# A change to a kernel

A Trainium2 kernel in Tile. Each change is traced through the code before it is run; then its result is given, and at the end why.

## The inputs

From the reference program:

~~~python
D_MODEL = 1024
BATCH = 1
SEQ = 512
DEPTH = 1
GRID_W = 64
HEAD_DIM = 64
N_Q_HEADS = 8
N_KV_HEADS = 2
Q_PER_KV = N_Q_HEADS // N_KV_HEADS
ATTN_WIDTH = N_Q_HEADS * HEAD_DIM
KV_WIDTH = N_KV_HEADS * HEAD_DIM
Q_BLOCK = 128
ROPE_THETA = 10000.0
AXIAL_DIM = HEAD_DIM // 2
SSD_D_INNER = D_MODEL
SSD_HEADDIM = 64
SSD_HEADS = SSD_D_INNER // SSD_HEADDIM
SSD_GROUPS = 2
SSD_HEADS_PER_GROUP = SSD_HEADS // SSD_GROUPS
SSD_STATE = 128
CONV_K = 5
CHUNK = 128
CONV_CH = SSD_D_INNER + 2 * SSD_GROUPS * SSD_STATE
N_BRANCH = 2
D_FF = ((8 * D_MODEL // 3 + 255) // 256) * 256
EPS = 1e-6
IN_SPLITS = (ATTN_WIDTH, KV_WIDTH, KV_WIDTH, SSD_D_INNER, CONV_CH, 2 * SSD_HEADS, N_BRANCH * D_MODEL)
D_IN_PROJ = sum(IN_SPLITS)
kernel_name = "hybrid_gqa_ssd_gated_sandwich_block"
_drawn_inputs = setup_inputs
def setup_inputs(seed: int = 0) -> dict:
    key = jax.random.key(seed)
    ks = jax.random.split(key, 24)
    L = DEPTH
    nrm = lambda k, shape, fan_in: jax.random.normal(k, shape, jnp.float32) * fan_in ** -0.5
    gain = lambda k, shape: 1.0 + 0.05 * jax.random.normal(k, shape, jnp.float32)
    dt0 = jnp.exp(jax.random.uniform(ks[6], (2, L, SSD_HEADS), jnp.float32, math.log(1e-3), math.log(1e-1)))
    dt_bias = dt0 + jnp.log(-jnp.expm1(-dt0))
    a_log = jnp.log(jax.random.uniform(ks[7], (2, L, SSD_HEADS), jnp.float32, 1.0, 16.0))
    return {
        "x": jax.random.normal(ks[0], (BATCH, SEQ, D_MODEL), jnp.float32),
        "w_in": nrm(ks[1], (L, D_MODEL, D_IN_PROJ), D_MODEL),
        "q_norm": gain(ks[2], (L, HEAD_DIM)),
        "k_norm": gain(ks[3], (L, HEAD_DIM)),
        "conv_w": nrm(ks[4], (L, CONV_K, CONV_CH), CONV_K),
        "conv_b": 0.02 * jax.random.normal(ks[5], (L, CONV_CH), jnp.float32),
        "dt_bias_f": dt_bias[0],
        "dt_bias_b": dt_bias[1],
        "a_log_f": a_log[0],
        "a_log_b": a_log[1],
        "d_skip": 1.0 + 0.1 * jax.random.normal(ks[8], (L, SSD_HEADS), jnp.float32),
        "ssd_norm": gain(ks[9], (L, SSD_D_INNER)),
        "w_attn_proj": nrm(ks[10], (L, ATTN_WIDTH, D_MODEL), ATTN_WIDTH),
        "w_ssd_proj": nrm(ks[11], (L, SSD_D_INNER, D_MODEL), SSD_D_INNER),
        "w_out": nrm(ks[12], (L, D_MODEL, D_MODEL), D_MODEL),
        "norm1_pre": gain(ks[13], (L, D_MODEL)),
        "norm1_post": gain(ks[14], (L, D_MODEL)),
        "norm2_pre": gain(ks[15], (L, D_MODEL)),
        "norm2_post": gain(ks[16], (L, D_MODEL)),
        "w_gate_up": nrm(ks[17], (L, D_MODEL, 2 * D_FF), D_MODEL),
        "w_down": nrm(ks[18], (L, D_FF, D_MODEL), D_FF),
    }
def setup_inputs(seed=0):
    import zlib
    import numpy as np
    out = dict(_drawn_inputs(seed))
    spreads = {}
    factors = {'q_norm': 8.0, 'k_norm': 8.0, 'conv_b': 2.845}
    for name, (base, spread) in spreads.items():
        noise = np.random.default_rng([zlib.crc32(name.encode()), seed]).standard_normal(out[name].shape)
        drawn = base * np.exp(spread * noise) if base else spread * noise
        out[name] = __import__('jax').numpy.asarray(drawn.astype(out[name].dtype))
    for name, factor in factors.items():
        out[name] = (out[name] * factor).astype(out[name].dtype)
    return out
~~~

## The kernel

This version passes the check below. Parts that the changes do not touch are left out, as marked.

~~~python
import numpy as np
from contextlib import ExitStack
from itertools import chain
import concourse.bass as bass
import concourse.tile as tile
from concourse import mybir
F32 = mybir.dt.float32
F32R = mybir.dt.float32r
BF16 = mybir.dt.bfloat16
I32 = mybir.dt.int32
U32 = mybir.dt.uint32
AF = mybir.ActivationFunctionType
ALU = mybir.AluOpType
AX = mybir.AxisListType
PSUM = bass.MemoryType.PSUM
DRAM = bass.MemoryType.DRAM
P = 128
D = 1024
S = 512
NT = S // P
KD = D // P
HD = 64
NQ = 8
NKV = 2
DFF = 2816
NF = DFF // P
EPS = 1e-6
NG = 2
XBH = 4
KVH = (0, 1, 3)
RBK = (5, 2)
RK = 5
XAT = (0, 0, 2, 4, 6, 8, 8, 8, 8)
WARM = 9
AHEAD = 2
C_TRIF, C_TRIB, C_ID, C_DEL, C_END = 0, 128, 256, 384, 392
R_DTB, R_AL, R_D, R_QK, R_END = 0, 32, 64, 80, 336
PAIRS = 8
NPLAIN = 3
class Halves:
    def __init__(self, tiles):
        self.tiles = tiles
    def __getitem__(self, at):
        p, c = at
        i = c.start // 512
        return self.tiles[i][p, c.start - 512 * i : c.stop - 512 * i]
class Block:
    def __init__(self, ctx, tc, a, out):
        self.tc, self.nc, self.a, self.out = tc, tc.nc, a, out
        self.V, self.A, self.G, self.T = tc.nc.vector, tc.nc.scalar, tc.nc.gpsimd, tc.nc.tensor
        pool = lambda name, bufs, **kw: ctx.enter_context(tc.tile_pool(name=name, bufs=bufs, **kw))
        self.cp = pool("cp", 1)
        self.tp = pool("tp", 6)
        self.wp = pool("wp", 3)
        self.mp = pool("mp", 1)
        self.ap = None
        self.early = ExitStack()
        self.bp = self.early.enter_context(tc.tile_pool(name="bp", bufs=4))
        self.sp = self.early.enter_context(tc.tile_pool(name="sp", bufs=1))
        self.pp = pool("pp", 2, space=PSUM)
        self.dp = pool("dp", 1, space=DRAM)
        self.n = 0
        self.wseq, self.wraw, self.wready = self.weights(), [], []
    def nm(self, s):
        self.n += 1
        return f"{s}_{self.n}"
    SLOTS = {"x": 14, "z": 8, "q": 15, "t": 17, "e": 17, "a": 4}
    def slot(self, tag, shape, dt=F32, name="s"):
        pool = {"t": self.mp, "a": self.ap}.get(tag, self.sp)
        return pool.tile([P] + list(shape), dt, tag=tag, name=self.nm(name), bufs=self.SLOTS[tag])
    def const(self, shape, dt=F32, name="c"):
        n = self.nm(name)
        return self.cp.tile(list(shape), dt, tag=n, name=n)
    def tiny(self, n, name="t", dt=F32):
        return self.tp.tile([P, 16], dt, tag=name, name=self.nm(name))[:, :n]
    def ps(self, tag):
        return self.pp.tile([P, 512], F32, tag=tag, name=self.nm(tag))
    def load(self, dst, src):
        self.nc.sync.dma_start(dst, src)
    def weights(self):
        a = self.a
        for k0, kn in ((0, 3), (3, 3), (6, 2)):
            yield a["w_kv"][:, k0 : k0 + kn, :], kn * 288, "d" if k0 == 6 else "v"
        for j in range(12):
            yield a["w_xbc"][j], 1024, "g" if j < 3 else "d"
        for n in range(2):
            for i in range(4):
                yield a["w_z"][n, i], 1024, "gv"[n]
        for j in range(2 * KD):
            yield a["w_g"][j], 1024, "v" if j < 2 else "d"
        for j in range(KD):
            yield a["w_ap"][j], 512, "g"
        for j in range(KD):
            yield a["w_sp"][j], 1024, "g"
        for j in range(KD):
            yield a["w_o"][j], 1024, "gggggvvv"[j]
    def wload(self):
        c = next(self.wseq, None)
        if c is not None:
            src, n, lo = c
            raw = self.wp.tile([P, 1024], F32, tag="raw", name=self.nm("raw"))
            self.load(raw[:, :n], src)
            self.wraw.append((raw, n, lo, src))
    def wnext(self, ahead=AHEAD):
        while len(self.wready) <= ahead and self.presplit():
            pass
        return self.wready.pop(0)
    def presplit(self):
        if not self.wraw:
            self.wload()
        if not self.wraw:
            return False
        raw, n, lo, src = self.wraw.pop(0)
        e = self.V if lo == "v" else self.G
        h, l = (self.wp.tile([P, 1024], F32R, tag=s, name=self.nm(s), bufs=4) for s in ("whi", "wlo"))
        self.A.copy(h[:, :n], raw[:, :n])
        if lo == "d":
            self.A.mul(l[:, :n], raw[:, :n], -1.0)
            self.G.dma_start(l[:, :n], src, accum_op=ALU.add)
        else:
            e.tensor_tensor(l[:, :n], raw[:, :n], h[:, :n].bitcast(F32), ALU.subtract)
        self.wready.append((h, l))
        return True
    def square_sum(self, dst, src, scale=1.0):
        j = self.tp.tile([P, 512], BF16, tag="junk", name=self.nm("junk"), bufs=1)
        self.A.activation(j, src, AF.Square, scale=scale, accum_out=dst)
    def row_rstd(self, ss, dst, sqrt=False):
        V = self.V
        s2 = ss.rearrange("p (t i) -> p t i", i=2)
        v = self.tiny(NT, "rv")
        V.tensor_tensor(v, s2[:, :, 0], s2[:, :, 1], ALU.add)
        V.tensor_scalar(v, v, 1.0 / D, EPS, ALU.mult, ALU.add)
        V.tensor_copy(dst, self.rsqrt(v, NT, sqrt))
        diag = self.slot("t", [NT, P], name="diag")
        V.tensor_tensor(diag, self.ident.unsqueeze(1).to_broadcast([P, NT, P]), dst.unsqueeze(2).to_broadcast([P, NT, P]), ALU.mult)
        return diag.rearrange("p t s -> p (t s)")
    def spread(self, diag, bank, tag):
        p = self.ps(bank)
        self.T.matmul(p, self.ones, diag, start=True, stop=True)
        row = self.slot(tag, [S], name="row")
        self.A.copy(row, p)
        return row
    def mm3(self, o, lh, ll, rh, rl, first, last):
        self.T.matmul(o, ll, rh, start=first, stop=False)
        self.T.matmul(o, lh, rl, start=False, stop=False)
        self.last_mm = self.T.matmul(o, lh, rh, start=False, stop=last)
    def hilo(self, hi, lo, src):
        self.last_hi = self.A.copy(hi, src)
        self.last_lo = self.V.tensor_tensor(lo, src, hi.bitcast(F32), ALU.subtract)
    def rsqrt(self, v, n, sqrt=False):
        V = self.V
        nv, y, t = (self.tiny(n, s) for s in ("rn", "ry", "rt"))
        V.tensor_scalar(nv, v, -0.5, None, ALU.mult)
        if sqrt:
            self.last_sqrt = self.A.activation(t, v, AF.Sqrt)
            V.reciprocal(y, t)
        return self.newton(v, nv, y, t, 1 if sqrt else 3)
    def newton(self, v, nv, y, t, steps):
        V = self.V
# ... lines 160 to 163 left out
        for _ in range(steps):
            if v.shape[-1] == 1:
                V.tensor_scalar(t, y, y, nv, ALU.mult, ALU.mult)
            else:
                V.tensor_tensor(t, y, y, ALU.mult)
                V.tensor_tensor(t, t, nv, ALU.mult)
            V.scalar_tensor_tensor(y, t, 1.5, y, ALU.add, ALU.mult)
        return y
    def rms_cols(self, halves, sqrt=False, scale=1.0):
        V, A = self.V, self.A
        ss = self.tiny(2, "ss")
        for i, h in enumerate(halves):
            self.square_sum(ss[:, i : i + 1], h, scale)
            if i == 0:
                V.tensor_scalar(ss[:, 0:1], ss[:, 0:1], 1.0 / D, EPS, ALU.mult, ALU.add)
        v = self.tiny(1, "rv")
        V.tensor_scalar(v, ss[:, 1:2], 1.0 / D, ss[:, 0:1], ALU.mult, ALU.add)
        return self.rsqrt(v, 1, sqrt)
    def gain(self, name, tag):
        g = []
        for i in range(2):
            t = self.slot(tag, [512], name="gn")
            self.load(t, self.a[name][i * 512 : i * 512 + 512].partition_broadcast(P))
            g.append(t)
        return g
    def setup(self):
# ... lines 190 to 193 left out
        raws = [self.wp.tile([P, 1024], F32, tag="raw", name=self.nm("raw")) for _ in range(3)]
        raws.append(Halves([self.slot("q", [512], name="raw") for _ in range(2)]))
        wh, wl = ([self.wp.tile([P, 1024], F32R, tag=n, name=self.nm(n), bufs=4) for _ in range(4)] for n in ("whi", "wlo"))
# ... lines 197 to 200 left out
        for k in range(KD):
            xT.append(self.slot("t", [S], name="xT"))
            self.load(xT[k], a["xT"][k * P : k * P + P])
            if k == 0:
                self.load(gcol, a["norm1_pre"])
            self.load(half(raws, k), a["w_q"][k // 2, :, k % 2 * 512 : k % 2 * 512 + 512])
            if k == 4:
                self.load(self.ident, a["cst"][:, C_ID : C_ID + P])
            for t, i in xs[XAT[k] : XAT[k + 1]]:
                self.load(x[t][i], a["x"][t * P : t * P + P, i * 512 : i * 512 + 512])
        for _ in range(3):
            self.wload()
# ... lines 213 to 216 left out
        with self.tc.manual_schedule(engines=engines):
# ... lines 218 to 223 left out
            for k in range(KD):
# ... lines 225 to 228 left out
                V.scalar_tensor_tensor(xl[k], xT[k], gcol[:, k : k + 1], xh[k].bitcast(F32), ALU.mult, ALU.subtract)
                last = (V if k < 1 else G).tensor_tensor(half(wl, k), half(raws, k), half(wh, k).bitcast(F32), ALU.subtract)
                for t, i in xs[XAT[k] : XAT[k + 1]]:
                    self.square_sum(ss[:, 2 * t + i : 2 * t + i + 1], x[t][i])
# ... lines 233 to 235 left out
            for k in range(KD):
                for t in range(NT):
                    tok = slice(t * P, t * P + P)
                    self.mm3(pq[t], xh[k][:, tok], xl[k][:, tok], half(wh, k), half(wl, k), k == 0, k == KD - 1)
                    if (k, t) == RBK:
                        T.matmul(rb, self.ones, diag, start=True, stop=True)
        self.hT = [[self.bp.tile([P, 4, S], F32R, tag="b8", name=self.nm("hT")) for _ in range(2)] for _ in range(2)]
# ... lines 243 to 254 left out
        with self.tc.issue_after(self.last_hi.ins):
            for t in range(NT):
                A.mul(q[t], pq[t], self.rstd[:, t : t + 1])
        self.load(cst[:, 0:C_ID], a["cst"][:, 0:C_ID])
        self.load(cst[:, C_DEL:C_END], a["cst"][:, C_DEL:C_END])
        self.identr = self.const([P, P], F32R, "identr")
        with self.tc.issue_after(last.ins):
            G.tensor_copy(self.identr, self.ident)
        self.rows = self.const([P, R_END], name="rows")
        self.load(self.rows, a["rows"].partition_broadcast(P))
        self.gssd = self.const([P, KD], name="gssd")
        self.load(self.gssd, a["ssd_norm"])
        self.cw = self.const([P, 12, 6], name="cw")
        self.load(self.cw, a["conv"])
        hr = self.slot("t", [4, 40], name="hr")
        self.hr = [hr[:, i] for i in range(4)]
# ... lines 271 to 273 left out
    def hk(self, T2, k, sl=slice(0, S)):
        return T2[0][k // 4][:, k % 4, sl], T2[1][k // 4][:, k % 4, sl]
    def rope_tables(self):
        V = self.V
        tab = self.slot("t", [2, NT, HD], name="tab")
        self.load(tab, self.a["rope"])
        cos, sin = tab[:, 0], tab[:, 1]
        gq = self.rows[:, R_QK : R_QK + 256].rearrange("p (i d) -> p i d", i=4)
# ... lines 282 to 288 left out
    def head_squares(self, src, i):
        sq = self.slot("t", [512], name="sq")
        self.A.activation(sq, src, AF.Square)
        self.V.tensor_reduce(self.hr[0][:, 8 * i : 8 * i + 8], self.hv(sq), AX.X, ALU.add)
    def head_rstd(self):
        ss, nv, y, t = self.hr
        self.V.tensor_scalar(ss, ss, 1.0 / HD, EPS, ALU.mult, ALU.add)
        self.V.tensor_scalar(nv, ss, -0.5, None, ALU.mult)
        self.newton(ss, nv, y, t, 3)
        self.hr = y
    def head_rope(self, src, cos, sin, nh):
        n = nh * HD
        h3 = lambda z: z.rearrange("p (h d) -> p h d", h=nh)
        v5 = lambda z: z.rearrange("p (h e b d) -> p h e b d", h=nh, e=2, b=2)
        b1, b2 = self.slot("t", [n], name="b1"), self.slot("t", [n], name="b2")
        for b in range(2):
            self.G.tensor_tensor(v5(b2)[:, :, :, b], v5(src)[:, :, :, 1 - b], sin(b), ALU.mult)
        self.V.tensor_tensor(h3(b1), h3(src), cos, ALU.mult)
        return b1, b2
    def head_norm(self, b1, b2, nh, r, e):
        h = b1.rearrange("p (h d) -> p h d", h=nh)
        self.V.tensor_tensor(b1, b1, b2, ALU.add)
        e.tensor_tensor(h, h, r.unsqueeze(2).to_broadcast([P, nh, HD]), ALU.mult)
        return h
    def trr(self, dst, src):
        self.T.transpose(dst.bitcast(F32R), src, self.identr)
    def qrope(self, q, t):
        tab = self.rs[:, 0, t].rearrange("p (e b d) -> p e b d", e=2, b=2)
        bb = self.head_rope(q, self.rc[:, 0, t].unsqueeze(1).to_broadcast([P, NQ, HD]),
                            lambda b: tab[:, :, b].unsqueeze(1).to_broadcast([P, NQ, 2, 16]), NQ)
        yield
        r = self.head_norm(*bb, NQ, self.hr[:, 8 * t : 8 * t + 8], self.G)
        yield
        for i in range(2):
            st = self.slot("t", [4, 2, HD], F32R, "stq")
            self.hilo(st[:, :, 0], st[:, :, 1], r[:, 4 * i : 4 * i + 4])
            self.stq[t].append(st)
        yield
    def q_transposed(self, h):
        p = self.ps("sb")
        for t in range(NT):
            self.trr(p[:, t * P : t * P + P], self.stq[t][h // 4][:, h % 4].rearrange("p e d -> p (e d)"))
        qT = self.slot("q", [S], F32R, "qT")
        (self.A.copy if h % 2 else self.V.tensor_copy)(qT, p)
        self.qT.append(qT)
    def kvproj(self):
# ... lines 335 to 341 left out
        self.vt = self.cp.tile([P, NT, NKV * HD], F32, tag="vt", name=self.nm("vt"))
# ... lines 343 to 345 left out
        for k in range(KD):
            for t, pk in enumerate(pks):
                hh, hl = self.hk(self.hT, k, slice(t * P, t * P + P))
                self.mm3(pk[:, :288], hh, hl, *w[k], k == 0, k == KD - 1)
        for t, pk in enumerate(pks):
            A.copy(kk[:, t], pk[:, :128])
# ... lines 352 to 354 left out
    def krope(self, kk):
        V, A = self.V, self.A
# ... lines 357 to 372 left out
    def k_transposed(self, half):
        for e in range(2):
            p = self.ps("sb")
            for i in range(4):
                self.trr(p[:, i * P : i * P + P], self.stk[half][e][:, i].rearrange("p e d -> p (e d)"))
            p4 = p.rearrange("p (t g s) -> p t g s", t=2, g=2)
            for g in range(NKV):
                dst = self.kT[g][e][:, half * 256 : half * 256 + 256].rearrange("p (t s) -> p t s", t=2)
                self.A.copy(dst, p4[:, :, g])
    def decays(self):
        V, A, T = self.V, self.A, self.T
        new = lambda name: self.const([P, NT, 32], name=name)
        packs = []
        def tmp(name):
            i = len(packs) % 4
            if i == 0:
                packs.append(self.slot("t", [4, NT, 32], name="dk"))
            else:
                packs.append(packs[-1])
            return packs[-1][:, i]
# ... lines 393 to 406 left out
        V.tensor_tensor(ln, ln, m, ALU.add)
        self.dt = dt = new("dt")
        V.scalar_tensor_tensor(dt, x, 0.0, ln, ALU.max, ALU.add)
        ea = self.rows[:, R_AL : R_AL + 32]
# ... lines 411 to 429 left out
        V.tensor_copy(f2(tot), p[:, 128:256])
        self.ecs, self.dec, self.wst = new("ecs"), new("dec"), new("wst")
        A.activation(self.ecs, fg, AF.Exp)
        A.activation(self.dec, tot, AF.Exp)
# ... lines 434 to 445 left out
        self.lT, self.rT = (self.cp.tile([P, NT, P], F32R, tag=n, name=self.nm(n)) for n in ("lT", "rT"))
# ... lines 447 to 453 left out
    def xbc(self, qs, kk, z):
# ... lines 455 to 458 left out
        def heads():
            self.head_squares(kk.rearrange("p t d -> p (t d)"), NT)
            self.head_rstd()
# ... lines 462 to 473 left out
        def silu():
            self.last_silu = A.activation(u[-1], u[-1], AF.Silu)
            if len(u) > 8:
                (self.BT if len(u) < 11 else self.CT).append(u[-1])
        engines = {getattr(mybir.EngineType, n) for n in ("PE", "Activation", "DVE", "Pool")}
        with self.tc.manual_schedule(engines=engines):
            for j in range(12):
# ... lines 481 to 487 left out
                for f in second:
                    f()
                un = self.slot("z" if j < 8 else "x", [S], name="u")
                A.activation(un, p, AF.Identity, bias=self.cw[:, j, 5:6], scale=self.cw[:, j, 2:3])
                if u:
# ... lines 493 to 506 left out
    def x_transposed(self, half, u, c):
        p = self.ps("sa")
        for i in range(4):
            self.T.transpose(p[:, i * P : i * P + P], u[4 * half + i][:, c * P : c * P + P], self.ident)
        self.A.copy(self.xs[c][half], p)
    def b_transposed(self, u):
        p = self.ps("sa")
        for c in range(NT):
            self.T.transpose(p[:, c * P : c * P + P], u[:, c * P : c * P + P], self.ident)
        b = self.slot("x", [NT, P], name="Bt")
        self.A.copy(b, p.rearrange("p (c n) -> p c n", c=NT))
        self.Bt.append(b)
    def chan_major(self, p, wh, wl, hT, sl=slice(0, S), ks=range(KD), first=True, last=True):
        ks = list(ks)
        for k in ks:
            hh, hl = self.hk(hT, k, sl)
            c = slice(k * P, k * P + P)
            self.mm3(p[:, sl], wh[:, c], wl[:, c], hh, hl, first and k == ks[0], last and k == ks[-1])
    def zproj(self):
        self.z = [[None, None] for _ in range(NT)]
        for n in range(2):
            w = [self.wnext(3 - i) for i in range(4)]
            for t in range(NT):
                p = self.ps("mm")
                for k in range(KD):
                    hh, hl = self.hk(self.hT, k, slice(t * P, t * P + P))
                    wh, wl = w[k // 2]
                    c = slice((k % 2) * 512, (k % 2) * 512 + 512)
                    self.mm3(p, hh, hl, wh[:, c], wl[:, c], k == 0, k == KD - 1)
                    if k == 3:
                        yield 2.6
# ... lines 538 to 541 left out
    def softmax_rows(self, h):
        V, A, T = self.V, self.A, self.T
# ... lines 544 to 560 left out
    def transpose_probs(self, prs):
        pt = []
        for k in range(NT):
            pp = self.ps("sb")
            for t in range(NT):
                self.T.transpose(pp[:, t * P : t * P + P], prs[t][:, k * P : k * P + P], self.ident)
            d = self.slot("t", [S], name="pt")
            (self.A.copy if k % 2 else self.V.tensor_copy)(d, pp)
            pt.append(d)
        return pt
# ... lines 571 to 593 left out
    def attn_proj(self):
        self.at = []
        for j in range(KD):
            wh, wl = self.wnext()
            p = self.ps("mm")
            for k in range(4):
                c = slice(k * P, k * P + P)
                self.mm3(p, wh[:, c], wl[:, c], *self.aT[k], k == 0, k == 3)
            at = self.slot("t", [S], name="at")
            self.A.copy(at, p)
            self.at.append(at)
    def spill(self, p):
        st = self.tp.tile([P, S], F32, tag="spill", name=self.nm("spill"), bufs=2)
        self.A.copy(st, p)
        n = self.nm("spd")
        d = self.dp.tile([P, S], F32, tag=n, name=n)
        self.load(d, st)
        return d
    def gates(self, js):
        for j in js:
            wh, wl = self.wnext()
            p = self.ps("mm")
            self.chan_major(p, wh, wl, self.hT)
            self.g_d[j] = self.spill(p)
            yield 5.2
    @staticmethod
    def hv(t):
        return t.rearrange("p (h d) -> p h d", h=8)
    def bch(self, t, c, d, g):
        return t[:, c, d * 16 + g * 8 : d * 16 + g * 8 + 8].unsqueeze(2).to_broadcast([P, 8, HD])
    def step(self, H, c, d, g):
        xw = self.slot("t", [512], name="xw")
        self.V.tensor_tensor(self.hv(xw), self.hv(self.xs[c][g]), self.bch(self.wst, c, d, g), ALU.mult)
        p = self.ps("sb")
        self.T.matmul(p, self.Bt[g][:, c], xw, start=True, stop=True)
        n = self.slot("t", [512], name="H")
        if H is None:
            self.A.copy(n, p)
        else:
            self.G.tensor_tensor(self.hv(n), self.hv(H), self.bch(self.dec, c, d, g), ALU.mult)
            self.V.tensor_tensor(n, n, p, ALU.add)
        return n
    def ssd_pre(self, c, g):
        V, A, T = self.V, self.A, self.T
# ... lines 638 to 649 left out
    def ssd_decay(self, c, g, b, cb):
        V, A, T = self.V, self.A, self.T
# ... lines 652 to 661 left out
        E = self.slot("t", [4, P], name="E")
# ... lines 663 to 667 left out
    def ssd_combine(self, c, g, yd, dcol, H):
        V, G, T = self.V, self.G, self.T
# ... lines 670 to 682 left out
    def ssd(self):
        V, T = self.V, self.T
# ... lines 685 to 694 left out
        def ahead(i):
            if i < len(units):
                c, g, b = units[i]
                if b == 0:
                    pre[c, g] = self.ssd_pre(c, g)
                E[i] = self.ssd_decay(c, g, b, pre[c, g][0])
# ... lines 701 to 718 left out
    def ssd_transposed(self):
        self.yT = [[self.bp.tile([P, 4, S], F32R, tag="b8", name=self.nm("yT")) for _ in range(2)] for _ in range(2)]
        for k in range(KD):
            p = self.ps(("sa", "sb")[k // 2 % 2])
            for c in range(NT):
                self.T.transpose(p[:, c * P : c * P + P], self.z[c][k // 4][:, (k % 4) * P : (k % 4) * P + P], self.ident)
            hi, lo = self.hk(self.yT, k)
            g = self.gssd[:, k : k + 1]
            self.A.mul(hi, p, g)
            self.V.scalar_tensor_tensor(lo, p, g, hi.bitcast(F32), ALU.mult, ALU.subtract)
    def y_rstd(self):
        diag = self.row_rstd(self.zss, self.rstd)
        self.ry = self.spread(diag, "sb", "t")
    def mix(self):
        V, A, G = self.V, self.A, self.G
        self.mT = []
        for j in range(KD):
# ... lines 736 to 743 left out
            for dst, src in ((ga, self.g_d[j]), (gs, self.g_d[KD + j])):
                self.load(dst, src)
            A.activation(ga, ga, AF.Sigmoid)
            A.activation(gs, gs, AF.Sigmoid)
# ... lines 748 to 754 left out
    def banks8(self):
        return [[self.ps(tag) for _ in range(2)] for tag in ("sa", "sb", "mm", "sc")]
    def token_major8(self, nk, ntail, lhs, epilogue):
        po = self.banks8()
        w = []
        def one(k, t, n):
            hh, hl = lhs(k)
            wh, wl = w[k]
            tok, c = slice(t * P, t * P + P), slice(n * 512, n * 512 + 512)
            self.mm3(po[t][n], hh[:, tok], hl[:, tok], wh[:, c], wl[:, c], k == 0, k == nk - 1)
        for k in range(nk):
            w.append(self.wnext())
# ... lines 767 to 779 left out
    def out_proj(self):
        V, A, G, T = self.V, self.A, self.G, self.T
        self.h2T = [[self.sp.tile([P, 4, S], F32R, tag="h", name=self.nm("h2T"), bufs=4) for _ in range(2)] for _ in range(2)]
        half = lambda i, t: [x[i][:, :, t * 256 : t * 256 + 256] for x in self.h2T]
        self.blk = {"A11": half(0, 0), "A12": half(1, 0), "A22": half(1, 1)}
        for n in ("R1", "R2", "R3", "R4"):
            self.blk[n] = [self.sp.tile([P, 4, 256], F32R, tag="R", name=self.nm(n), bufs=8) for _ in range(2)]
        g1, g2 = self.gain("norm1_post", "a"), self.gain("norm2_pre", "a")
        self.x2_d = []
        self.xss = self.const([P, 2 * NT], name="xss")
        plain = {}
        def blocks(m, t):
            ps = [self.ps(("sa", "sb", "mm", "sc")[t]) for _ in range(2)]
# ... lines 793 to 797 left out
            for i, p in enumerate(ps):
                if t < 2:
                    plain[t, i] = self.slot("e", [512], name="af")
                    A.copy(plain[t, i], p)
                else:
                    plain[t, i] = p
        def combine(t):
            a11, a12, a21, a22 = plain[t - 2, 0], plain[t - 2, 1], plain[t, 0], plain[t, 1]
            r = {n: self.slot("e", [512], name=n) for n in ("R3", "R2", "R1")}
            V.tensor_tensor(r["R3"], a11, a21, ALU.subtract)
# ... lines 808 to 812 left out
            for n, lo in (("R3", G), ("R4", V), ("R2", G), ("R1", V)):
                hi, l = (b[:, :, t % 2 * P : t % 2 * P + P] for b in self.blk[n])
                s4 = r[n].rearrange("p (k s) -> p k s", k=4)
                A.copy(hi, s4)
                lo.tensor_tensor(l, s4, hi.bitcast(F32), ALU.subtract)
        def epilogue(t, po):
            x = [self.slot("e", [512], name="xr") for _ in range(2)]
            for i in range(2):
                self.load(x[i], self.a["x"][t * P : t * P + P, i * 512 : i * 512 + 512])
            m = [self.slot("e", [512], name="m") for _ in range(2)]
            r = self.rms_cols(po, sqrt=True)
# ... lines 824 to 828 left out
            d = self.dp.tile([P, D], F32, tag=n, name=n)
            for i in range(2):
                self.load(d[:, i * 512 : i * 512 + 512], x[i])
            self.x2_d.append(d)
            for i in range(2):
                V.tensor_tensor(m[i], x[i], g2[i], ALU.mult)
            for i in range(2):
                self.square_sum(self.xss[:, 2 * t + i : 2 * t + i + 1], x[i])
            return lambda: blocks(m, t) if t != 2 else late.append((m, t))
        late = []
        rest = self.token_major8(KD, 4, lambda k: self.mT[k], epilogue)
        return (lambda: blocks(*late[0])), rest, combine
    def product(self, dst, w, a, start):
        ah, al = self.blk[a]
        for k in range(4):
            c = slice(k * P, k * P + P)
            for i, (x, y) in enumerate(((w[1][:, c], ah), (w[0][:, c], al), (w[0][:, c], ah))):
                self.T.matmul(dst, x, y[:, k], start=start and k == 0 and i == 0, stop=k == 3 and i == 2, skip_group_check=True)
    def ffn(self, blocks2, blocks3, combine):
        V, A, G = self.V, self.A, self.G
        self.act = []
        def raws(j):
            raw = [self.wp.tile([P, 1024], F32, tag="raw", name=self.nm("raw")) for _ in range(2)]
            for i in range(2):
                self.load(raw[i], self.a["w_gu"][j, :, 2 * i : 2 * i + 2, :])
            return raw
        def prepare_plain(j, wide=False):
            w = {}
            raw = raws(j)
            if wide:
                for i, names in enumerate((("B11", "B12"), ("B22", "B21"))):
                    hl = [self.wp.tile([P, 1024], F32R, tag=s, name=self.nm(s), bufs=4) for s in ("whi", "wlo")]
# ... lines 861 to 870 left out
        def plainly(p, w, u, sl):
            for i in range(2):
                wh, wl = w[f"B{i + 1}{u + 1}"]
                for k in range(4):
                    c = slice(k * P, k * P + P)
                    self.mm3(p[:, sl], wh[:, c], wl[:, c], self.h2T[0][i][:, k, sl], self.h2T[1][i][:, k, sl],
                             i == 0 and k == 0, i == 1 and k == 3)
        def prepare(j):
            wgu = self.a["w_gu"][j]
            raw = self.wp.tile([P, 1024], F32, tag="raw", name=self.nm("raw"))
            b11 = self.slot("e", [512], name="b11")
            p13 = self.wp.tile([P, 1024], F32, tag="raw", name=self.nm("raw"))
            self.load(p13, wgu[:, 0:2])
            self.load(b11, wgu[:, 0])
            self.load(raw, wgu[:, 2:4])
            G.dma_start(p13, wgu[:, 1:3], accum_op=ALU.add)
            b22, b21 = raw[:, :512], raw[:, 512:]
            w = {}
            def split(src, dst, lo):
                A.copy(dst[0], src)
                lo.tensor_tensor(dst[1], src, dst[0].bitcast(F32), ALU.subtract)
            w["B11"] = [self.slot("e", [512], F32R, "b11") for _ in range(2)]
            wide = [[self.wp.tile([P, 1024], F32R, tag=s, name=self.nm(s), bufs=4) for s in ("whi", "wlo")] for _ in range(3)]
# ... lines 894 to 905 left out
        spare = [self.cp.tile([P, S], F32, tag=tag, name=self.nm("act")) for tag in ("lT", "rT", "vt")]
        spare += [self.tp.tile([P, S], F32, tag="spill", name=self.nm("act"), bufs=2) for _ in range(2)]
        def activate(j, up, sign, g):
            V.tensor_tensor(g, g, rb, ALU.mult)
            A.activation(g, g, AF.Silu)
            act = self.slot("t", [S], name="act") if j < self.SLOTS["t"] else spare.pop(0)
            V.scalar_tensor_tensor(act, up, sign, g, ALU.mult, ALU.mult)
            self.act.append(act)
        def finish(j, w, u, x7, pw, g):
            self.product(u[:, :256], w["P1"], "R1", False)
            up = self.slot("e", [512], name="up")
            A.copy(up[:, :256], pw[:, :256])
            V.tensor_tensor(up[:, :256], up[:, :256], u[:, :256], ALU.add)
            V.tensor_tensor(up[:, 256:], x7, u[:, :256], ALU.add)
            activate(j, up, -1.0, g)
        first, whole = [], slice(0, S)
        for j in range(2):
            w = prepare_plain(j)
            ps = [self.ps("sa" if j == 0 else "sb") for _ in range(2)]
            for u in range(2):
                plainly(ps[u], w, u, slice(0, 256))
            first.append((w, ps))
            (blocks2, blocks3)[j]()
        last_hi = self.last_hi
        diag = self.row_rstd(self.xss, self.rstd, sqrt=True)
        with self.tc.issue_after(self.last_lo.ins):
            for t in (2, 3):
                combine(t)
        for j, (w, ps) in enumerate(first):
            for u in range(2):
                plainly(ps[u], w, u, slice(256, S))
            if j == 0:
                rb = self.spread(diag, "mm", "e")
        for j in range(NPLAIN):
            if j < 2:
                w, ps = first[j]
            else:
                with self.tc.issue_after(last_hi.ins):
                    w = prepare_plain(j, True)
                ps = [self.ps("sa") for _ in range(2)]
                for u in range(2):
                    plainly(ps[u], w, u, whole)
            g = self.slot("e", [512], name="g")
            V.tensor_tensor(g, ps[0], rb, ALU.mult)
            A.activation(g, g, AF.Silu)
            act = self.slot("t", [S], name="act")
            V.tensor_tensor(act, g, ps[1], ALU.mult)
            self.act.append(act)
        for j in range(NPLAIN, NF):
            with self.tc.issue_after(last_hi.ins):
                w = prepare(j)
            v, u = self.ps("sb"), self.ps("sa")
            self.product(v[:, :256], w["B21"], "A12", True)
            self.product(u[:, :256], w["B11"], "A11", True)
            if late:
                finish(*late)
            g = self.slot("e", [512], name="g")
            A.copy(g[:, :256], v[:, :256])
            V.tensor_tensor(g[:, :256], g[:, :256], u[:, :256], ALU.add)
            px, pw = self.ps("sc"), self.ps("mm")
            self.product(px[:, :256], w["P3"], "R3", True)
            x7 = self.slot("e", [256], name="x7")
            A.copy(x7, px[:, :256])
            self.product(pw[:, :256], w["B22"], "R4", True)
            self.product(u[:, :256], w["P2"], "R2", False)
            self.product(px[:, :256], w["P4"], "A22", False)
            A.copy(g[:, 256:], px[:, :256])
            V.tensor_tensor(g[:, 256:], g[:, 256:], u[:, :256], ALU.add)
            late = (j, w, u, x7, pw, g)
        return lambda: finish(*late)
    def mm3f(self, o, a, b, start=False):
        for i, (x, y) in enumerate(((a[1], b[0]), (a[0], b[1]), (a[0], b[0]))):
            self.T.matmul(o, x, y, start=start and i == 0, stop=i == 2, skip_group_check=True)
    def plain(self, k, t, n):
        ah, al, (wh, wl) = self.ops[k]
        tok, c = slice(t * P, t * P + P), slice(n * 512, n * 512 + 512)
        self.mm3f(self.bank[t, n], (ah[:, tok], al[:, tok]), (wh[:, c], wl[:, c]), k == 0)
    def down_operands(self, k, pool=None):
        ah, al = (pool.tile([P, S], F32R, tag="pa", name=self.nm("pa"), bufs=6) if pool else self.slot("a", [S], F32R, "pa")
                  for _ in range(2))
        self.hilo(ah, al, self.act[k])
        self.ops.append((ah, al, self.wnext()))
    def down_start(self, late):
        self.wseq = ((self.a["w_dn"][j], 1024, "v") for j in range(NF - 2 * PAIRS))
        self.bank, self.ops = {}, []
        for k in range(2):
            self.down_operands(k)
        for tag, n, ts in (("sc", 0, (2, 3)), ("sb", 0, (0, 1)), ("mm", 1, (0, 1)), ("sa", 1, (2, 3))):
            for t in ts:
                self.bank[t, n] = self.ps(tag)
                for k in range(2):
                    self.plain(k, t, n)
                if late:
                    late = late()
    def down(self, pool):
        V, A, G, T = self.V, self.A, self.G, self.T
        n0, wd, act = NF - 2 * PAIRS, self.a["w_dn"], self.act
        NG2 = PAIRS // 2
        new = lambda tag, shape, bufs, dt=F32: pool.tile([P] + shape, dt, tag=tag, name=self.nm(tag), bufs=bufs)
        chain = [new("ch", [2, 512], NG2) for _ in range(NG2)]
        p3 = [new("p3", [2, 512], NG2) for _ in range(NG2)]
        r1 = [new("r1", [256], PAIRS) for _ in range(PAIRS)]
        splits = [new("as", [2, 256], 10, F32R) for _ in range(10)]
        cs = [new("c", [512], 8) for _ in range(8)]
        def blk(g, k, n):
            j = n0 + k * PAIRS + 2 * g
            return wd[j : j + 2, :, n * 512 : n * 512 + 512].rearrange("k p c -> p k c")
        mm3, plain, bank = self.mm3f, self.plain, self.bank
        for k in range(1, n0):
            if k > 1:
                self.down_operands(k, pool)
                if k < n0 - 2:
                    for t, n in bank:
                        plain(k, t, n)
            if k == 1:
                gain = [new("gn", [512], 2) for _ in range(2)]
                for i in range(2):
                    self.load(gain[i], self.a["norm2_post"][i * 512 : i * 512 + 512].partition_broadcast(P))
            if k >= 2 and k - 2 < NG2:
                self.load(chain[k - 2], blk(k - 2, 0, 0))
        for t, n in reversed(bank):
            for k in (n0 - 2, n0 - 1):
                plain(k, t, n)
        c = {(t, 1): cs.pop() for t in (2, 3, 0, 1)}
        for (t, n), x in c.items():
            A.copy(x, bank[t, n])
        def wsplit(src):
            h, l = (self.wp.tile([P, 1024], F32R, tag=s, name=self.nm(s), bufs=4) for s in ("whi", "wlo"))
            src = src.rearrange("p k c -> p (k c)")
            A.copy(h, src)
            V.tensor_tensor(l, src, h.bitcast(F32), ALU.subtract)
            return h, l
        def asplit(src):
            t = splits.pop(0) if splits else new("as", [2, 256], 10, F32R)
            A.copy(t[:, 0], src)
            V.tensor_tensor(t[:, 1], src, t[:, 0].bitcast(F32), ALU.subtract)
            return t[:, 0], t[:, 1]
        def raw(g, k, n):
            t = self.wp.tile([P, 1024], F32, tag="raw", name=self.nm("raw")).rearrange("p (k c) -> p k c", k=2)
            self.load(t, blk(g, k, n))
            return t
        lo, hi = slice(0, 256), slice(256, S)
        a11, a12 = (lambda k: act[n0 + k][:, lo]), (lambda k: act[n0 + PAIRS + k][:, lo])
        a21, a22 = (lambda k: act[n0 + k][:, hi]), (lambda k: act[n0 + PAIRS + k][:, hi])
        stages = []
        def product(dst, b, a, start, after=None, sums=None, by_token=None, then=None):
            kept = []
            def prep(g):
                w = wsplit(b(g))
                for i in range(2):
                    kept.append((asplit(a(2 * g + i)), [y[:, i * 512 : i * 512 + 512] for y in w]))
                if after:
                    G.dma_start(chain[g], after(g), accum_op=ALU.add)
            def work(g):
                for k in (2 * g, 2 * g + 1):
                    x, wi = kept[k]
                    for t in range(1 if by_token else 2):
                        mm3(dst[t], [y[:, t * P : t * P + P] for y in x], wi, start and k == 0)
                    if sums:
                        sums(k)
                if g == NG2 - 1:
                    if by_token:
                        by_token()
                        for x, wi in kept:
                            mm3(dst[1], [y[:, P : 2 * P] for y in x], wi)
                    if then:
                        then()
            stages.extend((lambda g=g: prep(g), lambda g=g: work(g)) for g in range(NG2))
        def add(t, n, p, op=ALU.add):
            V.tensor_tensor(c[t, n], c[t, n], p, op)
        half = {}
        def begin(t, n):
            x = [new("x2", [512], 4) if t < 2 else self.slot("a", [512], name="x2") for _ in range(2)]
            for i in range(2):
                self.load(x[i], self.x2_d[t][:, i * 512 : i * 512 + 512])
            ss = self.tiny(2, "ss")
            self.square_sum(ss[:, 0:1], c[t, n], self.rstd[:, t : t + 1])
            V.tensor_scalar(ss[:, 0:1], ss[:, 0:1], 1.0 / D, EPS, ALU.mult, ALU.add)
            G.tensor_tensor(c[t, n], c[t, n], gain[n], ALU.mult)
            half[t] = x, ss
        def finish(t, n):
            x, ss = half[t]
            r2 = self.rstd[:, t : t + 1]
            self.square_sum(ss[:, 1:2], c[t, n], r2)
            (G if t < 2 else V).tensor_tensor(c[t, n], c[t, n], gain[n], ALU.mult)
            v = self.tiny(1, "rv")
            V.tensor_scalar(v, ss[:, 1:2], 1.0 / D, ss[:, 0:1], ALU.mult, ALU.add)
            r = self.rsqrt(v, 1, True)
            V.tensor_tensor(r, r, r2, ALU.mult)
            for i in (1 - n, n):
                V.scalar_tensor_tensor(c[t, i], c[t, i], r, x[i], ALU.mult, ALU.add)
                self.load(self.out[t * P : t * P + P, i * 512 : i * 512 + 512], c[t, i])
        u = [self.ps("sa") for _ in range(2)]
        a = [self.ps("mm") for _ in range(2)]
        x = [self.ps("sb") for _ in range(2)]
        v, y = [bank[t, 0] for t in (0, 1)], [bank[t, 0] for t in (2, 3)]
        def third_weights():
            for g in range(NG2):
                self.load(p3[g], blk(g, 0, 1))
                G.dma_start(p3[g], blk(g, 1, 1), accum_op=ALU.add)
        def sums2():
            for t in range(2):
                c[t, 0] = cs.pop()
                A.copy(c[t, 0], v[t])
                add(t, 0, u[t])
        def second(p):
            for t in range(2):
                add(2 + t, 1, p[t], ALU.subtract)
        def third():
            second(x)
            for t in range(2):
                begin(t, 0)
        def sums6():
            for t in range(2):
                c[2 + t, 0] = cs.pop()
                A.copy(c[2 + t, 0], u[t])
                add(2 + t, 1, u[t], ALU.subtract)
                add(t, 1, u[t], ALU.subtract)
                add(2 + t, 0, x[t])
                begin(2 + t, 1)
        def sums3():
            for t in range(2):
                add(t, 1, a[t], ALU.subtract)
        def last(t):
            add(t, 0, y[t - 2])
            finish(t, 0)
        between = {6: lambda: finish(0, 1), 7: lambda: finish(1, 1)}
        product(u, lambda g: chain[g], a11, True, lambda g: blk(g, 0, 1),
                lambda k: V.tensor_tensor(r1[k], a22(k), a21(k), ALU.subtract), then=third_weights)
        product(v, lambda g: raw(g, 1, 0), a12, False, None, lambda k: V.tensor_tensor(a21(k), a11(k), a21(k), ALU.subtract),
                then=sums2)
        product(a, lambda g: chain[g], lambda k: r1[k], True, lambda g: blk(g, 1, 1),
                lambda k: V.scalar_tensor_tensor(r1[k], r1[k], -1.0, a11(k), ALU.mult, ALU.subtract), then=lambda: second(a))
        product(x, lambda g: p3[g], a21, True, None,
                lambda k: V.scalar_tensor_tensor(a12(k), r1[k], -1.0, a12(k), ALU.mult, ALU.subtract), then=third)
        product(u, lambda g: chain[g], lambda k: r1[k], False, lambda g: blk(g, 1, 0), then=sums6)
        product(a, lambda g: raw(g, 1, 1), a12, False, then=sums3)
        product(y, lambda g: chain[g], a22, False, None, lambda k: between.get(k, int)(), lambda: last(2))
        stages[0][0]()
        for i, (_, work) in enumerate(stages):
            if i + 1 < len(stages):
                stages[i + 1][0]()
            work()
        last(3)
    @staticmethod
    def weave(main, main_us, fill, fill_us):
        done = at = 0.0
        for us in main:
            at += us
            while done / fill_us < at / main_us:
                n = next(fill, None)
                if n is None:
                    break
                done += n
        for _ in fill:
            pass
    def run(self):
        qs = self.setup()
        self.rope_tables()
        z = self.zproj()
        self.xbc(qs, self.kvproj(), z)
        self.g_d = [None] * (2 * KD)
        fill = chain(z, self.gates(range(NG)))
        decays = self.decays()
        next(decays)
        self.weave(self.attention(decays), 46.0, fill, 5.2 * (6 + NG))
        with self.tc.issue_after(self.last_exp.ins):
            for z in self.z:
                for i in range(2):
                    self.A.activation(z[i], z[i], AF.Silu)
        self.weave(self.ssd(), 41.0, self.gates(range(NG, 2 * KD)), 5.2 * (2 * KD - NG))
        self.ssd_transposed()
        self.attn_proj()
        self.mix()
        self.early.close()
        with self.tc.manual_schedule(engines={mybir.EngineType.PE}), \
                self.tc.tile_pool(name="la", bufs=1, reuse_waits="tile") as self.ap:
            with self.tc.tile_pool(name="lp", bufs=1, reuse_waits="tile") as self.sp:
                self.down_start(self.ffn(*self.out_proj()))
            with self.tc.tile_pool(name="lq", bufs=1, reuse_waits="tile") as pool:
                self.down(pool)
def shape_constants():
    i = np.arange(P)
    c = np.zeros((P, C_END), np.float32)
    c[:, C_TRIF : C_TRIF + P] = i[:, None] <= i[None, :]
    c[:, C_TRIB : C_TRIB + P] = i[:, None] >= i[None, :]
    c[:, C_ID : C_ID + P] = i[:, None] == i[None, :]
    c[:, C_DEL : C_DEL + 8] = ((i[:, None] % 64) // 4) % 8 == np.arange(8)[None, :]
    return c
def rope_tables():
    f = np.float32
    half = HD // 2
    inv = f(10000.0) ** (-np.arange(0, half, 2, dtype=f) / f(half))
    tok = np.arange(S)
    ang = [(tok // 64).astype(f)[:, None] * inv[None], (tok % 64).astype(f)[:, None] * inv[None]]
    cos = np.concatenate([np.cos(ang[0])] * 2 + [np.cos(ang[1])] * 2, 1)
    sin = np.concatenate([-np.sin(ang[0]), np.sin(ang[0]), -np.sin(ang[1]), np.sin(ang[1])], 1)
    lay = lambda tab: tab.reshape(NT, P, HD).transpose(1, 0, 2)
    return np.stack([lay(cos), lay(sin)], 1).astype(f)
def lay_out(inputs):
    g = {n: np.asarray(v)[0] for n, v in inputs.items()}
    w = g["w_in"]
    q, kv, z, xbc, dt, gt = (w[:, s] for s in (slice(0, 512), slice(512, 768), slice(768, 1792), slice(1792, 3328),
                                               slice(3328, 3360), slice(3360, 5408)))
    def rows(m, n, kk):
        K, N = m.shape
        return m.reshape(K // (P * kk), kk, P, N // n, n).transpose(3, 0, 2, 1, 4).reshape(N // n, K // (P * kk), P, kk * n)
    def pairs(m):
        gt, up = m[:NF], m[NF:]
        return np.stack([gt[..., :512], up[..., :512], up[..., 512:], gt[..., 512:]], 2)
    swap = np.arange(HD).reshape(2, 2, 16)[:, ::-1].reshape(HD)
    r = [g["dt_bias_f"], g["dt_bias_b"], g["a_log_f"], g["a_log_b"], g["d_skip"],
         g["q_norm"], g["q_norm"][swap], g["k_norm"], g["k_norm"][swap]]
    conv = np.concatenate([g["conv_w"], g["conv_b"][None]], 0)
    o = {
        "x": g["x"],
        "cst": shape_constants(),
# ... lines 1223 to 1237 left out
    for n in ("norm1_pre", "ssd_norm"):
        o[n] = g[n].reshape(KD, P).T
    for n in ("norm1_post", "norm2_pre", "norm2_post"):
        o[n] = g[n]
    return {n: np.ascontiguousarray(v) for n, v in o.items()}
def kernel(**inputs):
# ... lines 1244 to 1247 left out
    for n, v in lay_out(inputs).items():
        arrays[f"in_{n}"] = v
        a[n] = nc.dram_tensor(f"in_{n}", v.shape, mybir.dt.from_np(v.dtype), kind="ExternalInput").ap()
    out = nc.dram_tensor("out_0", (S, D), F32, kind="ExternalOutput").ap()
# ... lines 1252 to 1256 left out
~~~

## The check

Each version is built for the chip and then run in the instruction-level simulator with its race detector on. The run must end, and the outputs must be finite and agree with the reference within bounds. A version can fail by a data race, a semaphore race, a deadlock, NaN or inf, wrong values, a read of memory that it has not written, or a refusal by the build. The simulator fills memory that was never written with NaN and refuses most reads of bytes that still belong to an earlier tile. Tile gives a tile its slot at its first write; tiles of one tag take their slots in the order in which the code first writes them, while other ready work may be reordered; a deadlock over slots is found when the kernel is built.

## Change 1, to the kernel above

~~~diff
--- before.py
+++ after.py
@@ -35,7 +35,7 @@
 AHEAD = 2
 C_TRIF, C_TRIB, C_ID, C_DEL, C_END = 0, 128, 256, 384, 392
 R_DTB, R_AL, R_D, R_QK, R_END = 0, 32, 64, 80, 336
-PAIRS = 8
+PAIRS = 10
 NPLAIN = 3
 class Halves:
     def __init__(self, tiles):
@@ -1010,22 +1010,12 @@
         def blk(g, k, n):
             j = n0 + k * PAIRS + 2 * g
             return wd[j : j + 2, :, n * 512 : n * 512 + 512].rearrange("k p c -> p k c")
-        mm3, plain, bank = self.mm3f, self.plain, self.bank
-        for k in range(1, n0):
-            if k > 1:
-                self.down_operands(k, pool)
-                if k < n0 - 2:
-                    for t, n in bank:
-                        plain(k, t, n)
-            if k == 1:
-                gain = [new("gn", [512], 2) for _ in range(2)]
-                for i in range(2):
-                    self.load(gain[i], self.a["norm2_post"][i * 512 : i * 512 + 512].partition_broadcast(P))
-            if k >= 2 and k - 2 < NG2:
-                self.load(chain[k - 2], blk(k - 2, 0, 0))
-        for t, n in reversed(bank):
-            for k in (n0 - 2, n0 - 1):
-                plain(k, t, n)
+        mm3, bank = self.mm3f, self.bank
+        for g in range(NG2):
+            self.load(chain[g], blk(g, 0, 0))
+        gain = [new("gn", [512], 2) for _ in range(2)]
+        for i in range(2):
+            self.load(gain[i], self.a["norm2_post"][i * 512 : i * 512 + 512].partition_broadcast(P))
         c = {(t, 1): cs.pop() for t in (2, 3, 0, 1)}
         for (t, n), x in c.items():
             A.copy(x, bank[t, n])
@@ -1129,7 +1119,7 @@
         def last(t):
             add(t, 0, y[t - 2])
             finish(t, 0)
-        between = {6: lambda: finish(0, 1), 7: lambda: finish(1, 1)}
+        between = {8: lambda: finish(0, 1), 9: lambda: finish(1, 1)}
         product(u, lambda g: chain[g], a11, True, lambda g: blk(g, 0, 1),
                 lambda k: V.tensor_tensor(r1[k], a22(k), a21(k), ALU.subtract), then=third_weights)
         product(v, lambda g: raw(g, 1, 0), a12, False, None, lambda k: V.tensor_tensor(a21(k), a11(k), a21(k), ALU.subtract),
~~~

### Trace

**Step 1. The hunks.**
- Hunk 1: `PAIRS = 8` becomes `PAIRS = 10`. It feeds `down_start` (`NF - 2 * PAIRS`) and `down` (`n0`, `NG2`, the bufs of `ch`, `p3` and `r1`, the block indices and the stage count).
- Hunk 2: the loop over `k in range(1, n0)` and the closing `plain` loop go. `chain` is loaded in a loop over `NG2`, `gain` is loaded after it, and the tag `pa` of the pool `lq` is no longer used.
- Hunk 3: the keys of `between` go from 6, 7 to 8, 9.

**Step 2. Numbers.** `NF` = 2816 / 128 = 22. Before: `n0` = 22 - 16 = 6, `NG2` = 4. After: `n0` = 22 - 20 = 2, `NG2` = 5. The indices are `a11`: act 2..11, `a12`: act 12..21, with `a21` and `a22` on the same tiles' upper halves. Act 0 and 1 stay plain. `blk(4, 1, n)` starts at 2 + 10 + 8 = 20 and takes `wd[20:22]`, the last two rows. Nothing runs out of bounds.

**Step 3. Does removing the plain loops lose partial products?** `down_start` calls `down_operands` for k = 0, 1 and then `self.plain(k, t, n)` for both k in all eight banks. With `n0` = 2 the old loop would visit only k = 1, whose body is the gain load. The old closing loop would add k = 0 and 1 a second time. Its removal is therefore needed, and every plain term is present exactly once. `plain` starts a bank at k == 0, so each bank is initialised before `A.copy(x, bank[t, n])`.

**Step 4. Do the two weights of `down_start` run out?** The generator yields j = 0, 1. The first `wnext` loops `presplit` until it returns False with two entries ready, and pops one. The second pops the other. Both `pop(0)` calls find an entry, assuming that the earlier generator was drained, as its printed consumers suggest.

**Step 5. Space in `lq`.** Per partition, before: ch 4 x 4 KiB, p3 4 x 4, r1 8 x 1, as 10 x 2, c 8 x 2, pa 6 x 2, gn 2 x 2, x2 4 x 2 = 100 KiB. After: ch 20, p3 20, r1 10, as 20, c 16, gn 4, x2 8 = 98 KiB. The pool shrinks, so there is no refusal for space here.

**Step 6. First writers of the moved tiles.** `chain[0..4]` are each written by `self.load(chain[g], blk(g, 0, 0))` before `prep(g)` of the first product reads them. `p3[0..4]` are loaded in `third_weights`, which covers `range(NG2)`. `gain` is loaded before `begin`. `r1[0..9]` get their first write in `sums` of the first product, before the third product reads them. Every name has its writer. The accumulating DMA onto `chain[g]` comes after `wsplit` has read it, and Tile tracks both accesses.

**Step 7. `between`.** In the last product `sums(k)` runs for k = 0..9, so keys 8 and 9 are both reached in `work(4)`. `finish(0, 1)` and `finish(1, 1)` need `begin(0, 0)` and `begin(1, 0)`, done by `third`, and `c[0,1]`, `c[1,1]` complete after `sums3`. The values are in place.

**Step 8. The split slots over a product that keeps its operands.** `kept` holds the splits of every k. In an ordinary product, `work(g)` reads only `kept[2g]` and `kept[2g+1]`, so a `whi`/`wlo` pair is finished after its own `work(g)`. Four bufs serve one prep ahead of work. For the first product: prep(0), prep(1), work(0), prep(2), work(1), and so on; prep(4) takes the slots of prep(0), whose matmuls stand in work(0), already issued before. No trouble there.

**Step 9. The last product, which passes `by_token`.** The call is `product(y, lambda g: chain[g], a22, False, None, lambda k: ..., lambda: last(2))`; the seventh positional parameter is `by_token`. Then `for t in range(1 if by_token else 2)` does only `dst[0]` in each `work(g)`. The rest is in `work(NG2 - 1)`:
`for x, wi in kept: mm3(dst[1], [y[:, P : 2 * P] for y in x], wi)`.
So the `whi`/`wlo` pair of every g is read again at the very end. How many pairs must be live together?

One `wsplit` per g gives `NG2` pairs. Before, 4 pairs against `bufs=4`: an exact fit. Now 5 pairs against `bufs=4` in `for s in ("whi", "wlo")`, which the diff does not change.

By hand, for the stages of this product:
- prep(0)..prep(3) take the four slots of each tag, as the preceding product's pairs are released by its work.
- prep(4) is called before work(3). Its `A.copy(h, src)` is the first write of a fifth `whi` tile, and needs a slot from pair 0 (tiles of one tag are first written in code order).
- Pair 0 has accesses in work(0) and in the `for x, wi in kept` loop of work(4). Its release depends on all accessors, the late `dst[1]` matmuls included.
- work(4) begins with `mm3(dst[0], ...)` for k = 8, 9, which read pair 4, and only afterwards does the loop read pair 0.

**Step 10. Could reordering free pair 0 early?** The PE runs under `manual_schedule(engines={mybir.EngineType.PE})`, so its instructions keep their written order: pair 4's matmuls for k = 8, 9 stand ahead of pair 0's `dst[1]` matmuls. Hence the copy into pair 4 waits for pair 0's release, that release waits for the `dst[1]` matmuls, and those stand behind matmuls that wait for pair 4. The cycle is closed, and no engine choice outside PE touches it. The other free slots cannot help, because pairs 1 to 3 are held by the same loop.

**Step 11. The `as` tiles.** The last product keeps ten of them against ten bufs. Those for k = 8, 9 reuse the slots of the preceding product's k = 8, 9, released when its work(4) ends, so this count fits exactly and adds no second cycle.

**Step 12. Remaining places.** `cs` has eight tiles: four popped for column half 1, two in `sums2`, two in `sums6`, all independent of `PAIRS`. The tag `a` has four slots, used by the two operand pairs of `down_start` and later by `begin(2 + t, 1)`; the printed `plain` reads end before that. The left-out lines of `ffn` and `out_proj` do not mention the printed `down` tags as far as is visible, and nothing is claimed of them.

**Step 13. Weighing.** Coverage of the sums, indices, space and first writes holds. The one fault is a slot count: five retained weight pairs in a four-slot tag, with the order of PE fixed. It arises on every schedule and is met while the slots are being assigned at build, before any value is computed. The forecast is a deadlock.

Verdict before the run: it deadlocks (chance of passing: 3 in 100).

### Result

The version deadlocked.

~~~text
DeadlockException: Deadlock detected!
Tile whi_1710_8264 (needed by I-8266, InstTensorCopy from kernel.py::1025) is waiting for a slot of tag 'whi' of pool 'wp' (bufs=4); all of that tag's slots are held by whi_1694_8192, whi_1698_8216, whi_1702_8232, whi_1706_8248.
If the tiles on a line above must be live at the same time, raise bufs= for their tag or give some of them another tag.
  line 1242, in kernel: with tile.TileContext(nc) as tc, ExitStack() as ctx:
~~~

## Trying a fix

Step 9 found this fault. whi_1710 is the fifth pair's `A.copy(h, src)`; whi_1694, whi_1698, whi_1702 and whi_1706 are pairs 0 to 3, filling `bufs=4`. `PAIRS = 10` set it off. A fifth home is needed; the dead `p3` slots give it without more space.

~~~diff
--- before.py
+++ after.py
@@ -1020,6 +1020,9 @@
         for (t, n), x in c.items():
             A.copy(x, bank[t, n])
-        def wsplit(src):
-            h, l = (self.wp.tile([P, 1024], F32R, tag=s, name=self.nm(s), bufs=4) for s in ("whi", "wlo"))
+        def wsplit(src, spare=False):
+            if spare:
+                h, l = (new("p3", [1024], NG2, F32R) for _ in range(2))
+            else:
+                h, l = (self.wp.tile([P, 1024], F32R, tag=s, name=self.nm(s), bufs=4) for s in ("whi", "wlo"))
             src = src.rearrange("p k c -> p (k c)")
             A.copy(h, src)
@@ -1042,5 +1045,5 @@
             kept = []
             def prep(g):
-                w = wsplit(b(g))
+                w = wsplit(b(g), bool(by_token) and g > 3)
                 for i in range(2):
                     kept.append((asplit(a(2 * g + i)), [y[:, i * 512 : i * 512 + 512] for y in w]))
~~~

Only four pairs of the last product stay in `whi` and `wlo`. The fifth takes two of the five `p3` slots, last read by the fourth product's splits, three products earlier. Both shapes are 4 KiB, so `lq` stays at 98 KiB. The ten `as` tiles still fit exactly. What remains is a fault hidden behind the deadlock, such as a left-out layout line that assumes the old pairing; that seems unlikely. Chance of passing: 86 in 100.

The patched version passed the check.

The pass confirms that two freed `p3` slots end the slot cycle at build and that the values stay within bounds; the patched version was not run on a chip. The patch cures the fault and gives up no part of the change, only idle `p3` space. In the message `whi_1710` is the fifth pair's tile, and I-8266 is the `A.copy(h, src)` that first writes it; the try took the one for the other. The forecast called a fault in a left-out layout line unlikely, and this check met none. Raising `bufs=4` to 5 for both tags would take 8 KiB more per partition; it was not run.

## Why change 1 failed

Operands that a product keeps for a second pass over `kept` need, when all the splits come before that pass and the fixed order of the PE puts matmuls that read the last pair ahead of it, a slot for each tile of every pair, in one tag or spread over several as in the patch, since a tile's slot is released only after all its accessors. The rule comes from the message and the code. Before the change `NG2` was 4, so the last pair was split into a free slot and the second pass never had to release one for a later split.

On a chip. The build stops while the instructions are being ordered, so no program exists and nothing reaches a chip.

The trace in hindsight. The forecast was right. Steps 9 and 10 decided it, and they hold.

Step 3 is false where it says the old closing loop "would add k = 0 and 1 a second time" and that its "removal is therefore needed". `plain(0, ...)` passes `k == 0` as the start, so a second pass would restart each bank and give the same sum; with `n0` = 2 the loop would be redundant (not run).

Step 4 assumed the earlier generator drained, and step 12 left hidden lines open. The build reached the last product's fifth pair, and the patched version passed, which settles both for this check.

To carry over. When a change raises the trip count of a loop that keeps operands for a later second pass, count the tiles live at that pass against the tag's `bufs`, which here stayed at 4.
